# A change to a kernel

A Trainium2 kernel in Tile. Each change is traced through the code before it is run; then its result is given, and at the end why.

## The inputs

From the reference program:

~~~python
D_MODEL = 1024
BATCH = 1
SEQ = 256
DEPTH = 2
HEAD_DIM = 64
EPS = 1e-6
SWA_Q_HEADS = 8
SWA_KV_HEADS = 2
SWA_GROUP = SWA_Q_HEADS // SWA_KV_HEADS
WINDOW = 128
BLOCK = 128
SWA_WIDTH = SWA_Q_HEADS * HEAD_DIM
KV_WIDTH = SWA_KV_HEADS * HEAD_DIM
SSM_WIDTH = D_MODEL // 2
SSM_GROUP_CH = 16
SSM_GROUPS = SSM_WIDTH // SSM_GROUP_CH
SSM_STATE = 64
DT_MIN = 0.001
DT_MAX = 0.1
EVEN_IN = SWA_WIDTH + 2 * KV_WIDTH + SSM_WIDTH
EVEN_MIX = SWA_WIDTH + SSM_WIDTH
SB_HEADS = D_MODEL // HEAD_DIM
SB_WIDTH = SB_HEADS * HEAD_DIM
SB_BLOCK = 128
D_FF = -(-8 * D_MODEL // (3 * 256)) * 256
N_EVEN = (DEPTH + 1) // 2
N_ODD = DEPTH // 2
DEPTH_2 = 1
GLA_HEADS = 4
GLA_DK = 64
GLA_DV = 128
GLA_LOWRANK = 16
GLA_TAU = 16.0
GLA_CHUNK = 64
MOBA_HEADS = 8
MOBA_DH = 64
MOBA_BLOCK = 256
MOBA_TOPK = 3
MOBA_QCHUNK = 128
REL_BUCKETS = 32
REL_MAX_DIST = 128
MEM_LEN = 256
MEM_HEADS = 4
MEM_DH = 128
N_GROUPS = 4
EXPERTS_PER_GROUP = 8
N_EXPERTS = N_GROUPS * EXPERTS_PER_GROUP
def setup_inputs(seed=0):
    out = dict(first_inputs(seed))
    for name, value in second_inputs(seed + 1).items():
        if name != "x":
            out[name + "_2"] = value
    return out
def setup_inputs(seed=0):
    import zlib
    import numpy as np
    out = dict(_drawn_inputs(seed))
    spreads = {}
    factors = {'even_norm': 3.682,
     'q_norm': 5.761,
     'k_norm': 8.0,
     'sinks': 4.31,
     'ssm_a_re': 56.502,
     'ssm_c_im': 2.692,
     'ssm_b_glu': 8.0,
     'odd_norm': 2.729,
     'g_mem_2': 8.0,
     'g_mix_2': 3.109,
     'b_alpha_2': 3.601,
     'g_gla_head_2': 3.69,
     'g_cross_2': 8.0,
     'b_router_group_2': 28.896,
     'b_router_expert_2': 57.288,
     'g_final_2': 8.057,
     'g_moe_2': 8.0,
     'w_router_group_2': 2.77,
     'w_router_expert_2': 2.835}
    for name, (base, spread) in spreads.items():
        noise = np.random.default_rng([zlib.crc32(name.encode()), seed]).standard_normal(out[name].shape)
        drawn = base * np.exp(spread * noise) if base else spread * noise
        out[name] = __import__('jax').numpy.asarray(drawn.astype(out[name].dtype))
    for name, factor in factors.items():
        out[name] = (out[name] * factor).astype(out[name].dtype)
    return out
~~~

## The kernel

This version passes the check below. Parts that the changes do not touch are left out, as marked.

~~~python
import math
from contextlib import ExitStack
import numpy as np
import concourse.bass as bass
import concourse.tile as tile
from concourse import mybir
F32 = mybir.dt.float32
F32R = mybir.dt.float32r
BF16 = mybir.dt.bfloat16
I32 = mybir.dt.int32
AF = mybir.ActivationFunctionType
OP = mybir.AluOpType
AX = mybir.AxisListType
PSUM = bass.MemoryType.PSUM
P = 128
S = 256
D = 1024
# ... lines 18 to 24 stand in the diff
def bias_onehot():
    i = np.arange(512)
    dist = i - 127
    n = np.maximum(dist, 0)
    nf = np.maximum(n, 1).astype(np.float32)
    large = 16 + (np.log(nf / np.float32(16)) / np.float32(math.log(8.0))
                  * np.float32(16)).astype(np.int32)
# ... lines 32 to 37 left out
class K:
# ... lines 39 to 42 left out
    def pool(self, name, bufs=1, ctx=None, **kw):
# ... lines 44 to 52 left out
    def ps(self, name="ps"):
        return self.psum.tile([P, 512], F32, tag="ps", name=name)
# ... lines 55 to 59 left out
    def mm(self, out, lhsT, rhs, start, stop, **kw):
        self.lastmm = self.nc.tensor.matmul(out, lhsT, rhs, start=start, stop=stop, **kw).ins
# ... lines 62 to 66 left out
    def warm(self, ps, n):
        for _ in range(n):
            self.mm(ps[:, 0:P], self.ones, self.ones, True, True)
    def load(self, src):
        n1, n2 = src.shape[1], src.shape[2]
        w = self.wtile(n1, n2)
        with self.after(*self.queue):
            ins = self.nc.sync.dma_start(w, src).ins
# ... lines 75 to 77 left out
    def wtile(self, n1, n2):
        self.nw += 1
        return self.wrot[self.nw % len(self.wrot)]().rearrange("p (a b) -> p a b", a=n1)
    def grow(self, name, nw, nh, nt, ctx=None):
        ctx = ctx or self.ctx
        keep = self.wrot, self.hrot, self.trot
        def back():
            self.wrot, self.hrot, self.trot = keep
        ctx.callback(back)
# ... lines 87 to 94 left out
    def base(self):
        ctx = ExitStack()
        keep = self.wrot, self.hrot, self.nw, self.nh
        def back():
            self.wrot, self.hrot, self.nw, self.nh = keep
        ctx.callback(back)
        self.wrot, self.hrot, self.nw, self.nh = self.wbase, self.hbase, -1, -1
        return ctx
    def pre_next(self):
        if self.nexts:
            next(self.nexts.pop(0))
# ... lines 106 to 110 left out
    def split(self, w):
        n1, n2 = w.shape[1], w.shape[2]
        self.nh += 1
        t = self.hrot[self.nh % len(self.hrot)]().rearrange("p (c a b) -> p c a b", c=2, a=n1)
        h, l = t[:, 0], t[:, 1]
        with self.after(*self.hold):
            self.last = self.put_split(h, l, w, self.low)
# ... lines 118 to 132 left out
    def put_split(self, h, l, src, eng=None):
        return (self.nc.scalar.activation(h, src, AF.Copy).ins,
                (eng or self.nc.vector).tensor_tensor(l, src, h.bitcast(F32), op=OP.subtract).ins)
    def rsqrt(self, y, v, scale, pool, v2=None):
        V = self.nc.vector
        shp = list(v.shape)
# ... lines 139 to 141 left out
        if v2 is not None:
            V.tensor_scalar(x, v, v2, EPS, op0=OP.add, op1=OP.add)
        else:
            V.tensor_scalar(x, v, scale, EPS, op0=OP.mult, op1=OP.add)
        yi = y.bitcast(I32)
        V.tensor_scalar(yi, x.bitcast(I32), 1, None, op0=OP.arith_shift_right)
        V.tensor_scalar(xh, x, -0.5, None, op0=OP.mult)
        V.tensor_scalar(yi, yi, -1, 0x5F3759DF, op0=OP.mult, op1=OP.add)
        for _ in range(3):
# ... lines 151 to 156 left out
    def bcast_row(self, src, n):
        return bass.AP(tensor=src.tensor, offset=src.offset, ap=[[0, P], [1, n]])
    def gain(self, src, q=None):
        g = self.gpool.tile([P, D], F32, tag="gain", name="gain")
        (q or self.nc.gpsimd).dma_start(g, self.bcast_row(src, D))
        return g
    def inv_rms(self, xt):
        ss = self.small.tile([P, 2], F32, tag="ss", name="ss")
        for c in range(2):
            junk = self.junkp.tile([P, 512], BF16, tag="junk", name="junk")
            self.nc.scalar.activation(junk, xt[:, c * 512:(c + 1) * 512], AF.Square, scale=1.0 / 32,
# ... lines 168 to 171 left out
    def xT_pair(self, name):
        return (self.xpool.tile([P, 8, S], F32R, tag="xTh", name=name + "h"),
                self.xpool.tile([P, 8, S], F32R, tag="xTl", name=name + "l"))
    def gemm_ws(self, out, wp, xp, nk=8, f=0, ks=None, first=True, M=P):
        fs = slice(f * P, f * P + M)
        for k in ks or range(nk):
            self.mm3(out, (wp[0][:, k, fs], wp[1][:, k, fs]), (xp[0][:, k], xp[1][:, k]),
                     first and k == 0, k == nk - 1, skip_group_check=ks is not None)
    def gemm_ts(self, ps, halves, xp, cs=(0, 1)):
        for c in cs:
            wp = halves[c]
            for t in range(2):
                tk = slice(t * P, (t + 1) * P)
                for k in range(4):
                    kk = 4 * c + k
                    xh, xl = xp[0][:, kk, tk], xp[1][:, kk, tk]
                    o = ps[:, t * 256:(t + 1) * 256]
                    first = kk == 0 and t == 0
                    self.mm(o, xh, wp[0][:, k], first, False, skip_group_check=True)
                    self.mm(o, xh, wp[1][:, k], False, False, skip_group_check=True)
                    self.mm(o, xl, wp[0][:, k], False, kk == 7, skip_group_check=True)
    def ffn(self, x, i):
        nc, a = self.nc, self.a
        V = nc.vector
        wg, wu, wd = a["ffn_w_gate"][i], a["ffn_w_up"][i], a["ffn_w_down"][i]
        n = DFF // 256
        def gate_up(j):
            ld = [self.load_cols(w, j * 256) for w in (wg, wu)]
# ... lines 200 to 205 left out
        with ExitStack() as ctx:
# ... lines 207 to 209 left out
            hq = [[] for _ in range(n)]
            def down(j):
                return hq[j], self.wrows(wd, j * 256)
            for j in range(n):
                wp = gate_up(j) if j else w0
                ps = [self.ps("gu") for _ in range(2)]
                for ks in ((range(4), range(4, 8)) if j == 0 else (range(8),)):
                    for f in range(2):
                        for c in range(2):
                            self.gemm_ws(ps[f][:, c * S:(c + 1) * S], wp[f][c], xp, ks=ks, first=c == 0)
                            if j + f + c + ks[0] == 0:
                                nrm.part(1, 1)
                if j == 0:
                    r, R = nrm.both()
                    Rb = R[:, None].to_broadcast([P, 2, S])
# ... lines 225 to 233 left out
                if 0 < j < n - 1:
                    piece = down(j - 1)
# ... lines 236 to 238 left out
            late = [down(n - 2), down(n - 1)]
            self.finish(x, acc, late, False)
    def ktiles(self, m):
        return [(m[0][:, k], m[1][:, k]) for k in range(m[0].shape[1])]
# ... lines 243 to 245 left out
    def accumulate(self, acc, pieces, t, first, last, cs=(0, 1)):
        ts = slice(t * P, (t + 1) * P)
        k = [(lhs[f], wp[f]) for lhs, wp in pieces for f in range(len(lhs))]
        for c in cs:
            cols = slice(c * 512, (c + 1) * 512)
            for i, ((lh, ll), (wh, wl)) in enumerate(k):
                self.mm3(acc[t][c], (lh[:, ts], ll[:, ts]), (wh[:, 0, cols], wl[:, 0, cols]),
                         first and i == 0, last and i == len(k) - 1)
    def out_proj(self, x, pieces, mp, skew=1, hooks=(), acc=None):
# ... lines 255 to 286 left out
    def even(self, x):
# ... lines 288 to 306 left out
        for f in range(2):
            cs = slice(f * P, (f + 1) * P)
# ... lines 309 to 323 left out
        tw, order = [], []
        for c in range(2):
# ... lines 326 to 328 left out
            if c == 0:
                with self.after(*self.hold):
                    tw.append(self.split(tu[0][:, :, 0:P]))
                order = self.last
# ... lines 333 to 342 left out
        after = self.last[0]
# ... lines 344 to 432 left out
        def pieces(j):
            self.low = nc.gpsimd if j < 2 else None
            if j == 1:
                self.hold = [mixed]
            if j >= 2:
                return self.wrows(wo, j * 256)
            wt = self.wtile(2, D)
            for gq in range(2):
                src = bass.AP(tensor=wo.tensor, offset=wo.offset + (gq * 256 + j * 64) * D,
                              ap=[[D, 64], [128 * D, 2], [1, D]])
                nc.sync.dma_start(wt[64 * gq:64 * gq + 64], src)
            return [self.split(wt[:, f:f + 1]) for f in range(2)]
# ... lines 445 to 453 left out
        for sq, hs in ((qT, slice(0, 8)), (junk, slice(8, 10))):
# ... lines 455 to 496 left out
        self.last = self.put_split(mix[:, 0, :, ts], mix[:, 1, :, ts], o.rearrange("p (k n) -> p k n", k=4))
    def parity(self, nh):
        return list(range(0, nh, 2)) + list(range(1, nh, 2))
    def soft_exp(self, pool, s, nh, nk, score, bias, scale, sink8, rq=None):
        nc = self.nc
        order = self.parity(nh)
# ... lines 503 to 505 left out
        src = []
# ... lines 507 to 539 left out
    def transpose_p(self, pool, dst, s, den, nh, nk, diag=False):
# ... lines 541 to 547 left out
        for c in range(0, nh if not diag else 0, 4):
            hs = slice(c, c + 4)
# ... lines 550 to 561 left out
    def odd(self, x):
        nc, a = self.nc, self.a
        V = nc.vector
# ... lines 565 to 584 left out
        for c in (0, 2, 4, 5):
            cs = slice(c * P, (c + 1) * P)
# ... lines 587 to 600 left out
        for j in range(4):
# ... lines 602 to 604 left out
            for t in range(2):
                nc.scalar.activation(v[:, t, j * 256:(j + 1) * 256], pvs[j][:, t * 256:(t + 1) * 256], AF.Copy,
                                     scale=r[:, t:t + 1])
# ... lines 608 to 649 left out
    def stick(self, pp, q, k, v, mix, i):
        nc = self.nc
        V = nc.vector
# ... lines 653 to 662 left out
        nc.scalar.activation(e, e, AF.Exp, scale=-1.0)
        nc.scalar.activation(e, e, AF.Ln, bias=1.0)
        V.scalar_tensor_tensor(sp, zv, 0.0, e, op0=OP.max, op1=OP.add)
        for cs, n in ((slice(512, 768), P), (slice(0, 512), S)):
# ... lines 667 to 680 left out
        ps = z0
        for par in range(2):
            pr = slice(64 * par, 64 * par + 64)
            hs = slice((2 * i + par) * 64, (2 * i + par) * 64 + 64)
# ... lines 685 to 688 left out
    def bias_table(self, tp, ctx):
        nc = self.nc
        bias = tp.tile([P, 8, 256], F32, name="bias")
        oh = self.b8("oh")
        val, oh = oh[0:8, 512:1024], oh[0:33, 0:512]
# ... lines 694 to 699 left out
        ps = self.pa("bt")
# ... lines 701 to 707 left out
    def mixer(self, x):
        nc, a = self.nc, self.a
        V, G = nc.vector, nc.gpsimd
# ... lines 711 to 718 left out
        mp = self.pool("mix", 1, ctx)
# ... lines 720 to 742 left out
        for j in range(2):
            for t in range(2):
                nc.scalar.activation(rg[:, t, j * 256:(j + 1) * 256], pr[j][:, t * 256:(t + 1) * 256], AF.Silu,
                                     scale=r[:, t:t + 1])
# ... lines 747 to 767 left out
        for j in range(2):
            ps = self.ps("gv")
            ts(ps, 512 + j * 256)
            for t in range(2):
                nc.scalar.activation(vg[:, t, j * 256:(j + 1) * 256], ps[:, t * 256:(t + 1) * 256], AF.Copy,
                                     scale=r[:, t:t + 1])
# ... lines 774 to 777 left out
        ps = self.ps("alr")
# ... lines 779 to 783 left out
        ps = self.ps("la")
# ... lines 785 to 795 left out
        V.scalar_tensor_tensor(la, la, 0.0, d1, op0=OP.min, op1=OP.subtract)
        V.tensor_tensor_scan(cum, self.seg, la, 0.0, op0=OP.mult, op1=OP.add)
# ... lines 798 to 805 left out
        nc.scalar.activation(e2, d1, AF.Exp, scale=-1.0 / 16)
        nc.scalar.activation(e1, d1, AF.Exp, scale=1.0 / 16)
        nc.scalar.activation(e3, d2, AF.Exp, scale=-1.0 / 16)
        nc.scalar.activation(e4, cum, AF.Exp, scale=1.0 / 16)
        qb = self.b8("gqk").rearrange("p (i n) -> p i n", i=4)
        q, qs, ks, kl = [qb[:, i] for i in range(4)]
        V.scalar_tensor_tensor(two(q), two(psk[0]), 0.125, Rb, op0=OP.mult, op1=OP.mult)
        V.tensor_tensor(two(kr), two(psk[1]), Rb, op=OP.mult)
        V.tensor_tensor(ks, kr, e2, op=OP.mult)
        V.tensor_tensor(qs, q, e1, op=OP.mult)
        V.tensor_tensor(kl, kr, e3, op=OP.mult)
        V.tensor_tensor(q, q, e4, op=OP.mult)
# ... lines 818 to 831 left out
        for j in range(2):
            ps = self.ps("mv")
            ts(ps, 2576 + j * 256)
            for t in range(2):
                nc.scalar.activation(vm[:, t, j * 256:(j + 1) * 256], ps[:, t * 256:(t + 1) * 256], AF.Copy,
                                     scale=r[:, t:t + 1])
# ... lines 838 to 855 left out
        mg = [self.b8("merged", F32R).rearrange("p (k n) -> p k n", k=8) for _ in range(2)]
        wpj = [a["w_proj_gla_2"][0], a["w_proj_moba_2"][0]]
        for j in range(2):
            tw = [self.load(wpj[c][:, j * 512:(j + 1) * 512].rearrange("(k p) n -> p k n", p=P))
                  for c in range(2)]
            for f in range(4):
# ... lines 862 to 865 left out
                for c, o in enumerate((og, om)):
# ... lines 867 to 888 left out
        ps = self.pa("mo")
# ... lines 890 to 896 left out
    def gla(self, mp, qe, qs, ks, kl, vg, rg, e4, og):
        nc = self.nc
        V = nc.vector
# ... lines 900 to 902 left out
        for par in range(2):
# ... lines 904 to 906 left out
            for t in range(2):
                for f in range(2):
                    for n in range(2):
                        sl = tok(t, f, n)
                        self.mm(pv[64 * n:64 * n + 64, t, f], ks[pr, sl], qs[pr, sl], True, True)
            am = mp.tile([P, 4, 64], F32, name=f"att{par}")
            V.tensor_tensor(am, ps[:, 0:256].rearrange("p (m c) -> p m c", c=64),
                            self.causal64[:, None, :].to_broadcast([P, 4, 64]), op=OP.mult)
            att.append(am.rearrange("p (t f) c -> p t f c", t=2))
        ps = self.pa("klT")
        for t in range(2):
            for f in range(2):
                nc.tensor.transpose(ps[:, (2 * t + f) * P:(2 * t + f + 1) * P],
                                    kl[:, f * S + t * P:f * S + (t + 1) * P], self.ident)
        klt = mp.tile([P, 2, 2, P], F32)
        nc.scalar.activation(klt, ps.rearrange("p (t f n) -> p t f n", t=2, f=2), AF.Copy)
        yield
        pk = [self.pa("kv0"), self.pa("kv1")]
        for n in range(3):
            t, cp = divmod(n, 2)
            cr = slice(64 * cp, 64 * cp + 64)
            for f in range(2):
                for par in range(2):
                    h = 2 * f + par
                    self.mm(pk[cp][64 * par:64 * par + 64, t * 256 + f * P:t * 256 + (f + 1) * P],
                            klt[cr, t, f, 64 * par:64 * par + 64], vg[cr, t, h * P:(h + 1) * P], True, True)
        st = mp.tile([P, 768], F32, tag="st", name="st").rearrange("p (n f v) -> p n f v", n=3, f=2)
        nc.scalar.activation(st[:, 0], pk[0][:, 0:256].rearrange("p (f n) -> p f n", f=2), AF.Copy)
        for n in (1, 2):
            t, cp = divmod(n, 2)
            for f in range(2):
                last = f * S + n * 64 + 63
                V.scalar_tensor_tensor(st[:, n, f], st[:, n - 1, f], e4[:, last:last + 1],
                                       pk[cp][:, t * 256 + f * P:t * 256 + (f + 1) * P],
# ... lines 941 to 944 left out
        for t in range(2):
# ... lines 946 to 951 left out
            nc.scalar.activation(os_[:, t], ps, AF.Copy)
        for par in range(2):
# ... lines 954 to 956 left out
            for n in (1, 2, 3):
                t, cp = divmod(n, 2)
                for f in range(2):
                    self.mm(pv[64 * cp:64 * cp + 64, t, f], qe[pr, f * S + n * 64:f * S + n * 64 + 64],
# ... lines 961 to 971 left out
        for t in range(2):
            hs = slice(4 * t, 4 * t + 4)
            V.tensor_tensor(s4[:, hs], o4[:, hs], rs[:, hs, None].to_broadcast([P, 4, P]), op=OP.mult)
            nc.gpsimd.tensor_tensor(sq[:, t], sq[:, t], rg[:, t], op=OP.mult)
        yield
        for t in range(2):
            ps = self.pa("ogT")
            for i in range(4):
                nc.tensor.transpose(ps[:, i * P:(i + 1) * P], sq[:, t, i * P:(i + 1) * P], self.ident)
# ... lines 981 to 983 left out
    def mem_norm(self):
        nc, a = self.nc, self.a
        self.memctx = ExitStack()
        self.early = [self.pool("e0", 1, side="right")]
        mem = self.early[0].tile([P, 2048], F32, tag="w", name="mem").rearrange("p (t n) -> p t n", t=2)
# ... lines 989 to 994 left out
        nc.gpsimd.tensor_tensor(mem, mem, mn.g[:, None].to_broadcast([P, 2, D]), op=OP.mult)
        yield
        self.early.append(self.pool("e1", 1, side="right"))
# ... lines 998 to 1000 left out
        mn.part(0, 0)
        yield
        mn.part(0, 1)
        mn.part(1, 0)
        yield
        mn.part(1, 1)
        self.mem_n = mT, r, mn.spread(r)
        yield
    def mem(self, x):
        nc, a = self.nc, self.a
        V = nc.vector
# ... lines 1012 to 1022 left out
        self.grow("ch", 0, 4, 0, ctx)
        mp = self.pool("mem", 1, ctx)
# ... lines 1025 to 1029 left out
        lv = [bp().rearrange("p (k n) -> p k n", k=8) for _ in range(2)]
# ... lines 1031 to 1036 left out
        def keys(j):
            ps = self.ps("ck")
            for f in range(2):
                self.gemm_ws(ps[:, f * S:(f + 1) * S], w0[j][f], mT)
                if j + f == 0:
                    nrm.part(1, 1)
            V.tensor_tensor(k[:, 2 * j:2 * j + 2], ps.rearrange("p (t n) -> p t n", t=2),
                            Rm[:, None].to_broadcast([P, 2, S]), op=OP.mult)
        keys(0)
        wp = [[self.split(w[:, :, f * P:(f + 1) * P]) for f in range(2)] for w in lq]
        pq = [self.ps("cq") for _ in range(2)]
# ... lines 1048 to 1051 left out
        for j in range(2):
            V.tensor_tensor(qT[:, 2 * j:2 * j + 2], pq[j].rearrange("p (t n) -> p t n", t=2),
                            R[:, None].to_broadcast([P, 2, S]), op=OP.mult)
# ... lines 1055 to 1057 left out
        for j in range(2):
# ... lines 1059 to 1063 left out
            for t in range(2):
                nc.scalar.activation(v[:, t, j * 256:(j + 1) * 256], ps[:, t * 256:(t + 1) * 256], AF.Copy,
                                     scale=rm[:, t:t + 1])
# ... lines 1067 to 1074 left out
    def cross(self, pool, b, t, qT, k, v, om):
# ... lines 1076 to 1080 left out
        pT = self.transpose_p(pool, b[:, 1024:], att, den, 4, S)
        yield
        ps = self.pa("co")
        for i, h in enumerate(self.parity(4)):
            for b in range(2):
                self.mm(ps[:, h * P:(h + 1) * P], v[:, b, h * P:(h + 1) * P], pT[:, b, i], b == 0, b == 1)
        self.put_split(om[:, 0, :, ts], om[:, 1, :, ts], ps.rearrange("p (k n) -> p k n", k=4))
# ... lines 1088 to 1098 stand in the diff
        o = pool.tile([P, 2, n], F32, name=name)
        V.tensor_tensor_scan(c.rearrange("p t n -> p (t n)"), seg[:, 0:2 * n], ge.rearrange("p t n -> p (t n)"), 0.0,
                             op0=OP.mult, op1=OP.add)
        V.scalar_tensor_tensor(o, c, 1.0, ge, op0=OP.is_equal, op1=OP.mult)
        return o
    def route(self, pool, lg, seg4, seg8):
        nc = self.nc
        V = nc.vector
# ... lines 1107 to 1111 left out
        def over(m, n):
            return m[..., None].to_broadcast(list(m.shape) + [n])
        m1, m2, gm = t2("m1", 4), t2("m2", 4), t2("gm")
        e32, ge, em = t2("e32", 32), t2("ge", 4), t2("em", 32)
        V.tensor_reduce(m1, groups(el), axis=AX.X, op=OP.max)
        V.tensor_reduce(gm, gl, axis=AX.X, op=OP.max)
        V.tensor_tensor(groups(e32), groups(el), over(m1, 8), op=OP.is_ge)
        V.tensor_tensor(ge, gl, over(gm, 4), op=OP.is_ge)
# ... lines 1120 to 1122 left out
        V.tensor_reduce(m2, groups(em), axis=AX.X, op=OP.max)
        V.tensor_tensor(groups(o1), groups(o1), over(og, 8), op=OP.mult)
        V.tensor_tensor(groups(e32), groups(em), over(m2, 8), op=OP.is_ge)
        o2 = self.first_of(pool, e32, seg8, 32, "o2")
        V.tensor_tensor(groups(o2), groups(o2), over(og, 8), op=OP.mult)
        A, Wt = pool.tile([P, 2, 32], BF16, name="A"), t2("Wt", 32)
        V.tensor_tensor(A, o1, o2, op=OP.add)
# ... lines 1130 to 1136 left out
        V.tensor_tensor(p2, m2, m1, op=OP.subtract)
        nc.scalar.activation(p2, p2, AF.Exp)
        V.tensor_scalar(d, p2, 1.0, None, op0=OP.add)
        V.reciprocal(d, d)
        V.tensor_tensor(d, d, over(gs, 4), op=OP.mult)
        V.tensor_tensor(p2, d, p2, op=OP.mult)
        V.tensor_tensor(groups(Wt), groups(o1), over(d, 8), op=OP.mult)
        V.tensor_tensor(groups(o2), groups(o2), over(p2, 8), op=OP.mult)
        V.tensor_tensor(Wt, Wt, o2, op=OP.add)
        yield Wt
    def moe(self, x):
        nc, a = self.nc, self.a
        V = nc.vector
        wg, wu, wd = (a[n][0] for n in ("w_exp_gate_2", "w_exp_up_2", "w_exp_down_2"))
        xT = self.xpool.tile([P, 8, S], F32, tag="xTh", name="rT")
# ... lines 1152 to 1155 left out
        ctx = ExitStack()
        b = self.wbase[0]
        self.queue = [self.lastdma]
        def w1(i):
            pool = self.pool(f"moew{i}", 1, ctx)
            return lambda: pool.tile([P, 2048], F32, tag="w", name="w")
        mw = [w1(i) for i in range(9)]
# ... lines 1163 to 1170 stand in the diff
        seg4 = mp.tile([P, 8], F32)
        seg8 = mp.tile([P, 64], F32)
        for q, n in ((seg4, 4), (seg8, 8)):
            nc.gpsimd.memset(q, 1.0)
            nc.gpsimd.memset(q.rearrange("p (m n) -> p m n", n=n)[:, :, 0:1], 0.0)
        lg = mp.tile([P, 2, 36], F32, name="lg")
        pl = [self.ps("rt") for _ in range(2)]
        for t in range(2):
            if t:
                nrm.part(1, 1)
# ... lines 1181 to 1190 left out
        A = next(routes)
        ps = self.ps("rk")
        self.mm(ps[:, 0:64], self.before, A.rearrange("p t n -> p (t n)"), True, False)
        self.mm(ps[:, 32:64], self.ones16, A[:, 0], False, True)
        with self.after(self.lastmm):
            self.warm(warm, 5)
        rk = mp.tile([P, 2, 32], F32, name="rk")
# ... lines 1198 to 1210 stand in the diff
            for c in range(2):
                for k0 in range(4 * c, 4 * c + 4, n):
# ... lines 1213 to 1229 stand in the diff
            ot = mp.tile([P, 2, P], F32, tag="ot", name="ot")
# ... lines 1231 to 1251 stand in the diff
            hs = []
# ... lines 1253 to 1268 stand in the diff
                xe = next(nxt)
                next(nxt)
                next(nxt)
            else:
                self.tc.keep_in_program_order(nc.scalar.preload_act_table_set("sqrt_and_others"))
                o, xo = self.wtile(2, D), self.wtile(2, D)
# ... lines 1275 to 1297 stand in the diff
        self.spill(x, xo, nrm, r, rk, A, Wt, mp, gf, o)
        ctx.close()
    def final_gain(self):
        nc = self.nc
        w = self.wtile(2, D)
        row = self.a["g_final_2"]
        nc.sync.dma_start(w[0:1, 1], row.rearrange("(o n) -> o n", o=1))
        for c in range(2):
            cs = slice(c * 512, (c + 1) * 512)
            ps = self.ps("gf")
            self.mm(ps, self.ones[0:1], w[0:1, 1, cs], True, True)
            nc.scalar.activation(w[:, 0, cs], ps, AF.Copy)
        return w[:, 0]
    def final(self, x, g, o, fin, t, c):
        nc = self.nc
        V = nc.vector
        xs, gs, os_ = [[v[:, t, k * 512:(k + 1) * 512] if v is not g else v[:, k * 512:(k + 1) * 512]
# ... lines 1315 to 1320 left out
        V.scalar_tensor_tensor(os_[1], xs[1], r, gs[1], op0=OP.mult, op1=OP.mult)
        nc.scalar.activation(os_[0], os_[0], AF.Copy, scale=r)
        for k in range(2):
            nc.sync.dma_start(self.out[0, t * P:(t + 1) * P, k * 512:(k + 1) * 512], os_[k])
    def spill(self, x, xo, nrm, r, rk, A, Wt, mp, gf, o):
        nc, a, tc = self.nc, self.a, self.tc
        V = nc.vector
        ps = self.ps("cnt")
# ... lines 1329 to 1335 left out
        wg, wu, wd = (a[n][0] for n in ("w_exp_gate_2", "w_exp_up_2", "w_exp_down_2"))
        with tc.If(most > CAP):
            with tc.tile_pool(name="spd", bufs=1, space=bass.MemoryType.DRAM) as dp:
                dw = dp.tile([P, 2, 32], F32, name="dw")
                wv = mp.tile([P, 2, 32], F32, name="wv")
                V.scalar_tensor_tensor(wv, rk, float(CAP), Wt, op0=OP.is_gt, op1=OP.mult)
                nc.sync.dma_start(dw, wv)
                R = nrm.spread(r)
                xT = self.wtile(8, S)
                for t in range(2):
                    for c in range(2):
                        ps = self.ps("spT")
                        for i in range(4):
                            k = 4 * c + i
                            nc.tensor.transpose(ps[:, i * P:(i + 1) * P], x[:, t, k * P:(k + 1) * P], self.ident)
                        ks = slice(4 * c, 4 * c + 4)
                        V.tensor_tensor(xT[:, ks, t * P:(t + 1) * P], ps.rearrange("p (k n) -> p k n", k=4),
                                        self.gcol[:, ks, None].to_broadcast([P, 4, P]), op=OP.mult)
                hT = self.wtile(8, S)
                hT, up = hT[:, 0:4], hT[:, 4]
                cg = [self.wtile(4, 512) for _ in range(2)]
                cd = [self.wtile(2, D) for _ in range(2)]
                with tc.For_i(0, 32) as e:
                    we = mp.tile([P, 2, 1], F32, name="we")
                    nc.sync.dma_start(we, dw[:, :, bass.ds(e, 1)])
                    for i, w in enumerate((wg, wu)):
# ... lines 1362 to 1364 left out
                        for f in range(4):
# ... lines 1366 to 1369 left out
                            if i == 0:
                                V.tensor_tensor(hT[:, f], ps[:, 0:S], R, op=OP.mult)
                                nc.scalar.activation(hT[:, f], hT[:, f], AF.Silu)
                            else:
                                V.tensor_tensor(up, ps[:, 0:S], R, op=OP.mult)
                                V.tensor_tensor(hT[:, f], hT[:, f], up, op=OP.mult)
                    for c in range(2):
                        nc.sync.dma_start(cd[c], wd[bass.ds(e, 1), c * 256:(c + 1) * 256, :]
                                          .rearrange("o (k p) n -> p (o k) n", p=P))
                    for t in range(2):
                        for c in range(2):
                            y = self.ps("spy")
                            for f in range(4):
                                self.mm(y, hT[:, f, t * P:(t + 1) * P],
                                        cd[f // 2][:, f % 2, c * 512:(c + 1) * 512], f == 0, f == 3)
                            xs = xo[:, t, c * 512:(c + 1) * 512]
                            V.scalar_tensor_tensor(xs, y, we[:, t], xs, op0=OP.mult, op1=OP.add)
                fin = Norm(self, xo, None, None, (), pool=mp)
                for t in range(2):
                    for c in range(2):
                        self.final(xo, gf, o, fin, t, c)
# ... lines 1391 to 1393 left out
    def consts(self):
        nc = self.nc
        cp = self.cpool
        self.ones = cp.tile([P, P], F32, name="ones")
        nc.vector.memset(self.ones, 1.0)
        self.ident = cp.tile([P, P], F32, name="ident")
        nc.gpsimd.memset(self.ident, 1.0)
        self.made = nc.gpsimd.affine_select(out=self.ident, in_=self.ident, pattern=[[-1, P]],
                                            compare_op=OP.is_equal, fill=0.0, base=0, channel_multiplier=1).ins
    def late_consts(self):
        nc = self.nc
        cp = self.pool("late", side="right")
        self.ones16 = cp.tile([P, P], BF16, name="ones16")
        nc.gpsimd.memset(self.ones16, 1.0)
        self.before = cp.tile([P, P], BF16, name="before")
        nc.gpsimd.memset(self.before, 1.0)
        nc.gpsimd.affine_select(out=self.before, in_=self.before, pattern=[[1, P]], compare_op=OP.is_gt,
                                fill=0.0, base=0, channel_multiplier=-1)
        a = self.a
        self.wr = cp.tile([P, 8, 36], F32, name="wr")
        nc.gpsimd.dma_start(self.wr[:, :, 0:4], a["w_router_group_2"][0].rearrange("(k p) n -> p k n", p=P))
# ... lines 1415 to 1420 stand in the diff
    def run(self):
        nc, a = self.nc, self.a
        self.cpool = self.pool("const")
        self.small = self.pool("small", 2)
        self.gpool = self.pool("gain", 1)
        self.junkp = self.pool("junk", 1)
        self.xpool = self.pool("xT", 1)
# ... lines 1428 to 1433 left out
        x = self.cpool.tile([P, 2, D], F32, name="x")
# ... lines 1435 to 1439 left out
        names = [name for name, _ in stages]
        stages = stages[:names.index(self.stop)] if self.stop in names else stages
        self.nexts = [s for _, s in stages]
# ... lines 1443 to 1449 left out
        for _, stage in stages:
            if stage in self.nexts:
                self.pre_next()
            for _ in stage:
# ... lines 1454 to 1460 left out
class Norm:
    def __init__(self, k, x, g_row, name, xp=None, g=None, pool=None):
        self.k, self.x, self.pool = k, x, pool or k.nrm
        self.g = k.gain(g_row) if g is None and g_row is not None else g
        self.xp = k.xT_pair(name) if xp is None else xp
# ... lines 1466 to 1468 left out
    def part(self, t, c):
        k = self.k
        cs = slice(c * 512, (c + 1) * 512)
        if self.g is not None:
            if self.xg is None or (t, c) == (1, 1) and not self.kept:
                self.xg = k.xgbuf().rearrange("p (t n) -> p t n", t=2)
            k.nc.vector.tensor_tensor(self.xg[:, t, cs], self.x[:, t, cs], self.g[:, cs], op=OP.mult)
        xg = self.x if self.xg is None else self.xg
        ps = k.ps("psT")
        for i in range(4):
            k.turned = k.nc.tensor.transpose(ps[:, i * P:(i + 1) * P], xg[:, t, (4 * c + i) * P:(4 * c + i + 1) * P], k.ident).ins
        sl = (slice(None), slice(4 * c, 4 * c + 4), slice(t * P, (t + 1) * P))
        pv = ps.rearrange("p (k n) -> p k n", k=4)
        if self.gc:
            gc, tmp = self.gc
            k.nc.vector.tensor_tensor(tmp[sl], pv, gc[:, sl[1], None].to_broadcast([P, 4, P]), op=OP.mult)
            pv = tmp[sl]
        if len(self.xp) == 1:
            k.nc.scalar.activation(self.xp[0][sl], pv, AF.Copy)
        else:
            ins = k.put_split(self.xp[0][sl], self.xp[1][sl], pv)
            if self.pool is k.nrm:
                k.hold = list(ins)
    def keep(self, xg):
        self.xg, self.kept = xg, True
    def rms(self):
        k, nc, pool = self.k, self.k.nc, self.pool
        V = nc.vector
        ss = pool.tile([P, 2, 2], F32, tag="nss", name="nss")
        for t in range(2):
            for c in range(2):
                junk = k.junkp.tile([P, 512], BF16, tag="junk", name="junk")
                nc.scalar.activation(junk, self.x[:, t, c * 512:(c + 1) * 512], AF.Square, scale=1.0 / 32,
# ... lines 1502 to 1506 left out
    def rms_part(self, t, c):
        k, nc, pool = self.k, self.k.nc, self.pool
        V = nc.vector
        if self.r is None:
# ... lines 1511 to 1514 left out
        nc.scalar.activation(junk, self.x[:, t, c * 512:(c + 1) * 512], AF.Square, scale=1.0 / 32,
# ... lines 1516 to 1522 left out
        V.tensor_scalar(u, y, y, v, op0=OP.mult, op1=OP.mult)
        V.scalar_tensor_tensor(self.r[:, t:t + 1], u, 1.5, y, op0=OP.add, op1=OP.mult)
    def spread(self, r):
        k, nc, pool = self.k, self.k.nc, self.pool
        V = nc.vector
        dg = k.nrm.tile([P, 2, P], F32, tag="ndg", name="ndg")
        V.tensor_tensor(dg, k.ident[:, None].to_broadcast([P, 2, P]), r[:, :, None].to_broadcast([P, 2, P]),
                        op=OP.mult)
        ps = k.ps("R")
        k.mm(ps[:, 0:S], k.ones, dg.rearrange("p t n -> p (t n)"), True, True)
        R = pool.tile([P, S], F32, tag="nR", name="nR")
        nc.scalar.activation(R, ps[:, 0:S], AF.Copy)
# ... lines 1535 to 1538 left out
class S5:
# ... lines 1540 to 1543 left out
    def load_first(self):
# ... lines 1545 to 1548 left out
        for i, n in enumerate(("ssm_a_re", "ssm_a_im")):
# ... lines 1550 to 1559 left out
    def load_b(self):
        nc, a = self.nc, self.k.a
        self.bn = self.r0[:, 1024:1536].rearrange("p (c s q) -> p c s q", c=2, s=16)
        for c, n in enumerate(("ssm_b_re", "ssm_b_im")):
            nc.sync.dma_start(self.bn[:, c], bass.AP(tensor=a[n].tensor, offset=a[n].offset,
                                                     ap=[[16, P], [2048, 16], [1, 16]]))
    def load_rest(self):
# ... lines 1567 to 1572 left out
        for c, n in enumerate(("ssm_c_re", "ssm_c_im")):
# ... lines 1574 to 1581 left out
    def cmul(self, out, f, y, n):
        V = self.nc.vector
# ... lines 1584 to 1586 left out
        V.tensor_tensor(t1, f[:, 0:n], y[:, 1:2].to_broadcast(shp), op=OP.mult)
        V.tensor_tensor(t2, f[:, 1:n + 1], y[:, 0:1].to_broadcast(shp), op=OP.mult)
# ... lines 1589 to 1592 left out
    def scalars(self):
        nc, k, sp = self.nc, self.k, self.sp
        V = nc.vector
        sm, cx = self.sm, self.cx
        raw = self.raw
        V.tensor_copy(raw[:, 2].rearrange("s (g n) -> s g n", g=2), self.ldt[:, :, None].to_broadcast([16, 2, 64]))
        ps = k.pa("s5p")
        for i in range(3):
            self.first = nc.tensor.transpose(ps[:, i * 16:(i + 1) * 16], raw[:, i], k.ident[0:16, 0:16]).ins
# ... lines 1602 to 1606 left out
        V.tensor_tensor(th, ai, dt, op=OP.mult)
        V.tensor_tensor(adt, ar, dt, op=OP.mult)
        nc.scalar.activation(mag, adt, AF.Exp)
        kk = sm("kk")
        r = cx("r", 2)
        magic = 12582912.0
        V.tensor_scalar(kk, th, 1.0 / (2.0 * math.pi), magic, op0=OP.mult, op1=OP.add)
        V.tensor_scalar(kk, kk, -magic, None, op0=OP.add)
        V.scalar_tensor_tensor(r[:, 0], kk, -TWO_PI_1, th, op0=OP.mult, op1=OP.add)
        V.scalar_tensor_tensor(r[:, 0], kk, -TWO_PI_2, r[:, 0], op0=OP.mult, op1=OP.add)
        V.scalar_tensor_tensor(r[:, 0], kk, -TWO_PI_3, r[:, 0], op0=OP.mult, op1=OP.add)
# ... lines 1618 to 1624 left out
        mb = mag[:, None].to_broadcast([P, 2, 16])
# ... lines 1626 to 1634 left out
        V.tensor_tensor(t1, t3[:, 1:3], pr3[:, 0:1].to_broadcast([P, 2, 16]), op=OP.mult)
        V.tensor_tensor(t2, t3[:, 0:2], pr3[:, 1:2].to_broadcast([P, 2, 16]), op=OP.mult)
        V.tensor_tensor(t1, t1, t2, op=OP.add)
        w = cx("w")
        V.tensor_tensor(w[:, 0:2], t1, den[:, None].to_broadcast([P, 2, 16]), op=OP.mult)
# ... lines 1640 to 1646 left out
        V.tensor_tensor(self.mag4, mag, mag, op=OP.mult)
        V.tensor_tensor(self.mag4, self.mag4, self.mag4, op=OP.mult)
# ... lines 1649 to 1656 left out
        V, G = nc.vector, nc.gpsimd
# ... lines 1658 to 1690 left out
        V = nc.vector
# ... lines 1692 to 1707 left out
        k, V = self.k, self.nc.vector
# ... lines 1709 to 1711 left out
    def factors(self):
        nc, k, sp = self.nc, self.k, self.sp
        self.cd = cd = sp.tile([P, 2, 16, 16], F32, name="cd")
        for c in range(2):
# ... lines 1716 to 1720 left out
            for g in range(2):
                pr = slice(64 * g, 64 * g + 64)
                nc.scalar.activation(cd[pr, c].rearrange("p (j t) q -> p j t q", j=4), pv[pr, g], AF.Copy,
                                     scale=1.0 - 2.0 * c)
        ps = k.pa("s5d")
# ... lines 1726 to 1728 left out
    def outputs(self):
        nc, k, sp = self.nc, self.k, self.sp
        G = nc.gpsimd
        self.KT = k.xpool.tile([P, 16, 4, 32], F32, tag="xTh", name="KT")
# ... lines 1733 to 1737 left out
        for i in range(5):
            order = k.after(*([self.clear] if i > 3 else []))
# ... lines 1740 to 1773 left out
    def shuffle(self, uT):
        k = self.k
        self.U = self.sp.tile([P, 4, 4, 64], F32, name="U")
        for c in range(2):
            up = k.ps("U")
            for j in range(2):
                for b in range(4):
                    k.mm(up[32 * b:32 * b + 32, j * 256:(j + 1) * 256],
                         k.ident[:, 64 * c + 32 * j:64 * c + 32 * j + 32], uT[:, :, b], True, True,
                         tile_position=(0, 32 * b))
# ... lines 1784 to 1794 left out
        V = nc.vector
# ... lines 1796 to 1821 left out
    def gate(self, bglu, mix):
        nc, k = self.nc, self.k
        V = nc.vector
# ... lines 1825 to 1828 left out
        for b in range(4):
            for j in range(4):
                k.mm(yt[b // 2][32 * j:32 * j + 32, (b % 2) * 256:(b % 2) * 256 + 256],
                     k.ident[:, 32 * b:32 * b + 32], yg[:, j].rearrange("p t a -> p (t a)"), True, True,
                     tile_position=(0, 32 * j))
        yb = k.r8("yhl", F32R).rearrange("p (c k n) -> p c k n", c=2, k=4)
        yh, yl = yb[:, 0], yb[:, 1]
        for c in range(2):
            src = yt[c].rearrange("p (b t a) -> p b t a", b=2, t=4)
# ... lines 1838 to 1877 left out
~~~

## The check

Each version is built for the chip and then run in the instruction-level simulator with its race detector on. The run must end, and the outputs must be finite and agree with the reference within bounds. A version can fail by a data race, a semaphore race, a deadlock, NaN or inf, wrong values, a read of memory that it has not written, or a refusal by the build. The simulator fills memory that was never written with NaN and refuses most reads of bytes that still belong to an earlier tile. Tile gives a tile its slot at its first write; tiles of one tag take their slots in the order in which the code first writes them, while other ready work may be reordered; a deadlock over slots is found when the kernel is built.

## Change 1, to the kernel above

~~~diff
--- before.py
+++ after.py
@@ -18,7 +18,7 @@
 EPS = 1e-6
 NEG = -1e30
 DFF = 2816
-CAP = 64
+CAP = 32
 TWO_PI_1 = 6.28125
 TWO_PI_2 = 0.0019350051879882812
 TWO_PI_3 = 2.0 * math.pi - TWO_PI_1 - TWO_PI_2
@@ -1088,11 +1088,14 @@
     def moe_loads(self):
         self.early = [lambda v=v: v.tile([P, 2048], F32, tag="w", name="w") for v in self.early] + [self.trot[-1]]
         self.first = []
-        for w, (c, i) in zip(self.early, ((0, 0), (0, 1), (1, 0))):
+        for i, w in enumerate(self.early):
             w = w().rearrange("p (k n) -> p k n", k=4)
-            self.nc.sync.dma_start(w, self.a["w_exp_gate_2"][0][i, c * 512:(c + 1) * 512, :]
-                                   .rearrange("(k p) n -> p k n", p=P))
+            self.nc.sync.dma_start(w, self.in_rows(self.a["w_exp_gate_2"][0][i], 0))
             self.first.append(w)
+    def in_rows(self, w, c):
+        return w.rearrange("(p c k) n -> c p k n", c=2, k=4)[c]
+    def out_rows(self, w, c):
+        return w.rearrange("(p c k) n -> c p k n", c=2, k=2)[c]
     def first_of(self, pool, ge, seg, n, name):
         V = self.nc.vector
         c = pool.tile([P, 2, n], F32, name="fo_c", tag=f"fo_c{n}")
@@ -1163,8 +1166,7 @@
         mp = self.pool("moe", 1, ctx)
         hb = [lambda: self.hbpool.tile([P, 2048], F32, tag="wh", name="w")] * 2
         self.wrot = (self.early + self.trot[:1] + [b, lambda: self.xpool.tile([P, 2048], F32, tag="xTl", name="w"), b, b]
-                     + hb + mw[4:5] + hb + [mw[i] for i in (8, 7, 0, 3, 2, 1, 5, 6)]
-                     + [lambda: self.xpool.tile([P, 2048], F32, tag="xTh", name="w")])
+                     + hb + mw[4:5] + hb + [mw[i] for i in (8, 7, 0, 3, 2, 1, 5, 6)])
         self.nw = 2
         io = mp.tile([P, CAP], F32)
         nc.gpsimd.iota(io, pattern=[[1, CAP]], base=1, channel_multiplier=0, allow_small_or_imprecise_dtypes=True)
@@ -1198,13 +1200,17 @@
         V.scalar_tensor_tensor(rk, ps[:, 0:64].rearrange("p (t n) -> p t n", t=2), 1.0, A, op0=OP.add, op1=OP.mult)
         pctx = ExitStack()
         acc = self.accs(pctx)
+        xk = self.xpool.tile([P, 2, 8, P], F32, tag="xTh", name="xk")
+        for t in range(2):
+            nc.scalar.activation(xk[:, t], x[:, t].rearrange("s (p k) -> s k p", k=8), AF.Copy, scale=r[:, t:t + 1])
+        oh = {}
+        def four(m):
+            return m.rearrange("p t (i n) -> p t i n", i=4)
+        def over(m, p):
+            return m[:, :, 4 * p:4 * p + 4, None].to_broadcast([P, 2, 4, CAP])
         def gather(p):
-            oh = mp.tile([P, 2, P], F32, tag="oh", name="oh")
-            for t in range(2):
-                for i in range(2):
-                    e = 2 * p + i
-                    V.tensor_scalar(oh[:, t, i * CAP:(i + 1) * CAP], io, rk[:, t, e:e + 1], r[:, t:t + 1],
-                                    op0=OP.is_equal, op1=OP.mult)
+            oh[p] = mp.tile([P, 2, P], F32, tag=f"oh{p % 2}", name="oh")
+            V.tensor_tensor(four(oh[p]), io[:, None, None].to_broadcast([P, 2, 4, CAP]), over(rk, p), op=OP.is_equal)
             xe = mp.tile([P, 8, P], F32, tag="xe", name="xe")
             yield xe
             n = 4 if p else 2
@@ -1213,17 +1219,13 @@
                     ps = self.ps("xg")[:, 0:n * P].rearrange("p (k n) -> p k n", k=n)
                     for i in range(n):
                         for t in range(2):
-                            self.mm(ps[:, i], x[:, t, (k0 + i) * P:(k0 + i + 1) * P], oh[:, t], t == 0, t == 1)
+                            self.mm(ps[:, i], xk[:, t, k0 + i], oh[p][:, t], t == 0, t == 1)
                     ks = slice(k0, k0 + n)
-                    V.tensor_tensor(xe[:, ks], ps, self.gcol[:, ks, None].to_broadcast([P, n, P]), op=OP.mult)
+                    V.tensor_tensor(xe[:, ks], ps, self.gcol8[:, ks, None].to_broadcast([P, n, P]), op=OP.mult)
                 yield
         def scatter(p):
-            ow = mp.tile([P, 2, P], F32, tag="ow", name="ow")
-            for t in range(2):
-                for i in range(2):
-                    e = 2 * p + i
-                    V.tensor_scalar(ow[:, t, i * CAP:(i + 1) * CAP], io, rk[:, t, e:e + 1], Wt[:, t, e:e + 1],
-                                    op0=OP.is_equal, op1=OP.mult)
+            ow = oh.pop(p)
+            V.tensor_tensor(four(ow), four(ow), over(Wt, p), op=OP.mult)
             ps = self.ps("owT")
             for t in range(2):
                 nc.tensor.transpose(ps[:, t * P:(t + 1) * P], ow[:, t], self.ident)
@@ -1231,21 +1233,23 @@
             V.tensor_copy(ot, ps[:, 0:256].rearrange("p (t n) -> p t n", t=2))
             return ot
         def pieces(src, fine):
-            src = [v.rearrange("(k p) n -> p k n", p=P) for v in src]
+            n1, n2 = src[0].shape[1:]
             if not fine:
                 return [self.first.pop(0) if self.first else self.load(v) for v in src]
-            w = [self.wtile(4, 512) for _ in src]
-            for k in range(4):
-                for i in range(2):
+            w = [self.wtile(n1, n2) for _ in src]
+            for k in range(n1):
+                for i in range(4):
                     with self.after(*self.queue):
                         self.queue = [nc.sync.dma_start(w[i][:, k], src[i][:, k]).ins]
             return w
+        def part(m, k, i):
+            return m[:, k, CAP * i:CAP * i + CAP]
         nxt = gather(0)
         xe = next(nxt)
         next(nxt)
         Wt = next(routes)
-        for p in range(16):
-            last = p == 15
+        for p in range(8):
+            last = p == 7
             if last:
                 gf = self.final_gain()
             y = self.gpool.tile([P, 2, 512], F32, tag="gain", name="y")
@@ -1253,16 +1257,18 @@
             for w in (wg, wu):
                 ps = self.ps("gu")
                 for c in range(2):
-                    ch = pieces([w[2 * p + i, c * 512:(c + 1) * 512, :] for i in range(2)], last and w is wu and c == 1)
-                    order = [(k, i) for k in range(4) for i in range(2)]
-                    for k, i in sorted(order, key=lambda o: o[1]) if p == 0 and w is wg and c == 0 else order:
-                        self.mm(ps[64 * i:64 * i + 64, :], xe[:, 4 * c + k, 64 * i:64 * i + 64],
-                                ch[i][:, k], c == 0 and k == 0, c == 1 and k == 3)
+                    ch = pieces([self.in_rows(w[4 * p + i], c) for i in range(4)], last and w is wu and c == 1)
+                    for k in range(4):
+                        for i in range(4):
+                            self.mm(ps[CAP * i:CAP * i + CAP, :], part(xe, 4 * c + k, i), ch[i][:, k],
+                                    c == 0 and k == 0, c == 1 and k == 3, tile_position=(0, CAP * i))
                     next(nxt, None)
                 hs.append(ps)
             s = y[:, 0]
             nc.scalar.activation(s, hs[0], AF.Silu)
-            V.tensor_tensor(s, s, hs[1], op=OP.mult)
+            sk = y[:, 1].rearrange("s (k p) -> s k p", k=4)
+            turn = "s (k p) -> s k p" if last else "s (p k) -> s k p"
+            V.tensor_tensor(sk, s.rearrange(turn, k=4), hs[1].rearrange(turn, k=4), op=OP.mult)
             ot = scatter(p)
             if not last:
                 nxt = gather(p + 1)
@@ -1275,23 +1281,39 @@
                 fin = Norm(self, xo, None, None, (), pool=mp)
             ps = self.ps("hT")
             for f in range(4):
-                nc.tensor.transpose(ps[:, f * P:(f + 1) * P], s[:, f * P:(f + 1) * P], self.ident)
+                nc.tensor.transpose(ps[:, f * P:(f + 1) * P], sk[:, f], self.ident)
             hT = mp.tile([P, 4, P], F32, tag="hT", name="hT")
             nc.scalar.activation(hT, ps.rearrange("p (f n) -> p f n", f=4), AF.Copy)
-            for h in range(2):
-                cs = slice(h * 512, (h + 1) * 512)
-                ch = pieces([wd[2 * p + i, :, cs] for i in range(2)], last)
-                yp = self.ps("y")
-                for k in range(4):
-                    for i in range(2):
-                        self.mm(yp[64 * i:64 * i + 64, :], hT[:, k, 64 * i:64 * i + 64], ch[i][:, k], k == 0, k == 3)
+            yps = [None, None]
+            def down(h, k, ch, kk):
+                if yps[h] is None:
+                    yps[h] = self.ps("y")
+                for i in range(4):
+                    self.mm(yps[h][CAP * i:CAP * i + CAP, :], part(hT, k, i), ch[i][:, kk],
+                            k == 0, k == 3, tile_position=(0, CAP * i))
+            def back(h):
                 if h == 0 or last:
-                    nc.scalar.activation(y[:, h], yp, AF.Copy)
+                    nc.scalar.activation(y[:, h], yps[h], AF.Copy)
                 else:
-                    V.tensor_copy(y[:, h], yp)
+                    V.tensor_copy(y[:, h], yps[h])
                 for t in range(2):
                     self.mm(acc[t][h], ot[:, t], y[:, h], p == 0, last)
-                    if last:
+            if not last:
+                for c in range(2):
+                    ch = pieces([self.out_rows(wd[4 * p + i], c) for i in range(4)], False)
+                    for k in range(2):
+                        for h in range(2):
+                            down(h, 2 * c + k, [v[:, :, h * 512:(h + 1) * 512] for v in ch], k)
+                for h in range(2):
+                    back(h)
+            else:
+                for h in range(2):
+                    cs = slice(h * 512, (h + 1) * 512)
+                    ch = pieces([wd[4 * p + i, :, cs].rearrange("(k p) n -> p k n", p=P) for i in range(4)], True)
+                    for k in range(4):
+                        down(h, k, ch, k)
+                    back(h)
+                    for t in range(2):
                         V.tensor_tensor(xo[:, t, cs], x[:, t, cs], acc[t][h], op=OP.add)
                         self.final(xo, gf, o, fin, t, h)
         pctx.close()
@@ -1415,6 +1437,8 @@
         nc.gpsimd.dma_start(self.wr[:, :, 4:36], a["w_router_expert_2"][0].rearrange("(k p) n -> p k n", p=P))
         self.gcol = cp.tile([P, 8], F32, name="gcol")
         nc.gpsimd.dma_start(self.gcol, a["g_moe_2"][0].rearrange("(k p) -> p k", p=P))
+        self.gcol8 = cp.tile([P, 8], F32, name="gcol8")
+        nc.gpsimd.dma_start(self.gcol8, a["g_moe_2"][0].rearrange("(p k) -> p k", k=8))
         self.br = cp.tile([P, 36], F32, name="br")
         nc.gpsimd.dma_start(self.br[:, 0:4], self.bcast_row(a["b_router_group_2"][0], 4))
         nc.gpsimd.dma_start(self.br[:, 4:36], self.bcast_row(a["b_router_expert_2"][0], 32))
~~~

### Trace

1. The diff, hunk by hunk.
- `CAP` goes from 64 to 32: `io` is [128,32], and the test `most > CAP` in `spill` moves.
- `moe_loads`: three early loads become experts 0, 1, 2, half c=0, through the new `in_rows`; `out_rows` is added.
- `wrot` loses its `xTh` entry.
- New `xk` in tag `xTh`; `gather` builds `oh[p]` in tags `oh0`/`oh1` with one instruction, reads `xk` and `gcol8`.
- `scatter` scales `oh[p]` in place.
- `pieces` takes four sources, shapes from `src[0]`.
- Loop of 8 trips, four experts each, column tiles of 32 partitions; `sk` in `y[:, 1]`.
- Down projection: `down`, `back`, two PSUM tiles `yps`, a row split for p<7, a column split for p=7.
- `gcol8` loaded by DMA.

2. Do the input features line up? `in_rows` is `"(p c k) n -> c p k n"` with c=2, k=4, so p=128 and row = 8p+4c+k. `xk[:, t]` is `"s (p k) -> s k p"`, k=8, so `xk[s,t,k,p] = x[s,t,8p+k]·r`. The gather matmul with `xk[:, t, k0+i]` puts feature 8p+(k0+i) on partition p of `xe[:, k0+i]`. `gcol8[p,k] = g[8p+k]`. The gate matmul pairs `part(xe, 4*c+k, i)` with `ch[i][:, k]`: feature 8p+4c+k on both sides. For c=1, k=3, p=127 that is row 1023. The factor `r` left `oh` and entered `xk`, once. The mapping agrees.

3. Hidden features. For p<7, `sk[s,k,q] = s[s,4q+k]·up[s,4q+k]`, so `hT[q,f]` holds hidden 4q+f. `out_rows` gives row 4q+2c+k; `down(h, 2*c+k, ..., k)` uses `hT[:, 2c+k]` with `ch[i][:, k]`, the same index. Tiles are [128,2,1024], 2048 elements. For p=7 `turn` is `(k p)`, hidden 128k+q, and the weights use `(k p) n -> p k n`, shape [128,4,512]. `n1, n2` are 4, 512 there and in the fine gate load. Both branches match.

4. One-hot. `four(oh[p])` is [128,2,4,32]; `over(rk,p)` takes experts 4p..4p+3 (28..31 at p=7). `io` runs 1..32, `rk` is rank+1 times `A`, 0 where unrouted, so unrouted tokens never match. Both inputs start at partition 0, three free dims. `oh[p]` is read by the matmuls of `gather(p)`; all of them are traced before `scatter(p)`: for p=0 the second half comes at the first `next(nxt, None)`, for later p both halves come with the three `next(nxt)`. The in-place scale therefore follows its readers. `gather(p+1)` takes the other tag; `oh0` at p=2 waits only on the transposes of `scatter(0)`, which are far earlier.

5. Accumulation bits. Each expert writes partitions 32i..32i+31, one quadrant. The Trainium skill, "PSUM — Partial Sum Buffer", states that a first matmul clears bits for the bank only on the quadrants it writes, so the four groups are independent. `down` starts on `k == 0` (c=0,k=0) and stops on `k == 3` (c=1,k=1), per `yps[h]`, each its own bank. `tile_position=(0, CAP*i)` equals the output's start partition, row 0 for all. Four column tiles with full contraction have that same form in `S5.shuffle`, and the position rule itself is met.

6. `y[:, 1]` has two uses. `sk` is written, read by four transposes, then overwritten by `back(1)`; `y[:, 0]` is read by the `sk` multiply, then overwritten by `back(0)`. One tile, tracked by Tile, reads before writes in program order. The `sk` multiply has one PSUM input, which is legal.

7. PSUM slots. `acc` holds four banks, leaving at most four for tag `ps`. Per trip the first writes run: gu, gu, owT, xg, xg, hT, y0, y1. owT needs one free slot with both gu still possibly live (three). The gu tiles are released by ACT and DVE work that needs no further bank. xg, hT each release after one copy. y0 and y1 are live together, two slots, since `down` alternates h. The pool size is not printed; three slots suffice for progress, two also, as gu releases before owT is needed.

8. Does `xk` deadlock on `xTh`? `xpool` has one buffer. `rT` holds the tag until the router matmuls finish; `r` comes from the norm of `x`, and `rk` is already traced after them. `xk` is 2·8·128·4 = 8192 bytes, the size of `rT`. The rotation entry that would have claimed `xTh` is removed in the same change. `spill` transposes from `x` with the old `gcol` and takes no tile of tag `xTh`. No cycle arises.

9. Weight rotation length: 3 + 1 + 4 + 2 + 1 + 2 + 8 = 21 entries, `nw = 2`, so indices 0..2 are the early loads. At p=0, c=0, `pieces` pops three and loads expert 3 at index 3; `self.first` is then empty. Four tiles are live per call. Indices 4, 6, 7 use `b` and 8, 9, 11, 12 use `hb`; the buffer counts of those pools are left out. Which windows occur? p=0: index 3; then 4–7, 8–11, 12–15, down 16–19, then 20,0,1,2. The window 4–7 holds three `b` tiles at once, 8–11 three `hb` tiles.

10. Would three live tiles of one tag block? The matmul order is k outer, i inner: on TensorE, k=0 needs all four tiles before k=3 of expert 0 releases its slot. With fewer than three slots for `b`, the load of index 7 waits for a release behind a matmul that needs index 7. In the passing version pairs were used: 6 and 7 (`b`, `b`) adjacent demand at least two slots. The list names `b` three times and `hb` four times, which fits a ring with one entry per slot, three and four, but the pool lines are not printed and no verdict rests on them.

11. Long-lived tiles in the last trip. Loads: p=0 takes 21 tiles (nw 3..23), p=1..6 take 24 each, nw = 167. `gf` is 168, index 0. Gate and up take 169..184, indices 1..16. `o`, `xo` are 185, 186, indices 17, 18. Down h=0 takes 187..190: indices 19, 20, 0, 1.

12. Index 0 again. 189 mod 21 = 0, the early pool `e0`, created as `self.pool("e0", 1, side="right")`, one buffer, tag `w`. `gf` occupies it and is read by `self.final(xo, gf, ...)` and later by `spill`. The tile `w[2]` of down h=0 needs that slot at its first DMA, so it waits for the release of `gf`. `gf` is released after `final`, which reads `xo`, which adds `acc[t][0]`, which needs `back(0)`, which needs `down` for expert i=2 reading `w[2]`. The cycle closes. Count check: each non-last trip is gate 2×4, up 2×4, down 2×4 = 24; p=0 pops three, hence 21; 2+21+144 = 167. If `self.early` at `moe_loads` starts with `e0`, as `mem_norm` builds it, the clash is on that pool; independent of the index, `gf` and the tile 21 allocations later share an entry, with 16+2+3 = 21.

13. Remaining places. `spill` under `most > 32` may now run; it adds tokens with `rk > CAP`, consistent with `io`. `gcol8` is written by its DMA before the first gather. SBUF changes are small: `oh`+`ow` become `oh0`+`oh1`, `io` shrinks, `gcol8` adds 32 bytes.

14. Weighing. Indexing, banks and in-place uses close. The last trip makes 21 allocations after `gf` on a ring of 21 while `gf` must outlive them, in a one-buffer pool; this holds on every schedule and ranks above the possible shortage in step 10, which is of the same kind. The build is expected to find a deadlock over slots.

Verdict before the run: it deadlocks (chance of passing: 6 in 100).

### Result

The version deadlocked.

~~~text
DeadlockException: Deadlock detected!
Tile w_11046 (needed by I-11050, InstDMACopy from kernel.py::1243) is waiting for a slot of tag 'w' (without tag= or offset=, a tile's tag is its name) of pool 'e0' (bufs=1); all of that tag's slots are held by w_10907.
If the tiles on a line above must be live at the same time, raise bufs= for their tag or give some of them another tag.
  line 1898, in kernel: with tile.TileContext(nc) as tc:
~~~

## Trying a fix

Step 12 found this fault: `w_10907` is `gf`, holding the only slot of `e0` (bufs=1), and `w_11046`, first written by I-11050, is the third weight of down h=0. Tag `xTh`, idle after the last read of `xk`, can hold `gf` outside the ring.

~~~diff
--- before.py
+++ after.py
@@ -1322,5 +1322,5 @@
     def final_gain(self):
         nc = self.nc
-        w = self.wtile(2, D)
+        w = self.xpool.tile([P, 2, D], F32, tag="xTh", name="gfin")
         row = self.a["g_final_2"]
         nc.sync.dma_start(w[0:1, 1], row.rearrange("(o n) -> o n", o=1))
~~~

`gather(7)`, the last reader of `xk`, is traced before `final_gain`, and the new tile has the same 8192 bytes. The last trip then uses ring indices 0..15 for gate and up, 16 and 17 for `o` and `xo`, 18..20 and 0..4 for down, and 5..10 in `spill`, so no long-lived tile is met again. The remaining risk is a value or race fault, perhaps in `spill` at `CAP` 32, that the deadlock hid. Chance of passing: 83 in 100.

The patched version passed the check.

The patched version passed, so the run confirms that the slot cycle is gone once `gf` lies in tag `xTh`; it was not run on a chip. The patch cures the fault for the check and undoes no part of the change. It adds one dependency, since the row load into `gf` waits for the readers of `xk`. The result does not show whether the inputs entered the `most > CAP` branch of `spill`. The indices given for `spill`, and its six tiles counted below, take in only the printed `wtile` calls, since parts of `spill` are left out.

## Why change 1 failed

When an entry of the ring comes round again and its pool has no free slot, the tile that holds the slot must have no reader left that depends on the new tile. The ring comes from `self.wrot[self.nw % len(self.wrot)]` in `wtile`. Before the change the ring had 22 entries and 8+2+4 = 14 tiles followed `gf`, 20 with the six that `spill` takes, so the ring never returned to it.

On a chip. The build stops while the instructions are being ordered, so no program exists and nothing reaches a chip.

The trace in hindsight. Step 12 decided it, with the count of step 11. Step 3 has one slip that does not touch the verdict: it speaks of a fine gate load, but the fine load is that of the up weights (`last and w is wu and c == 1`). Step 14 miscounts: the last trip makes 16+2+8 = 26 allocations after `gf`, and the 21st is the one that clashes. The order of first writes in step 7 holds for p=1 to 6 only: at p=0 two `xg` tiles of `gather(0)` come between the two `gu` tiles, and the last trip begins with two `gf` tiles of PSUM and has no `xg` tile. Steps 7 and 10 turn on pool sizes that are left out; step 12 assumed that `self.early` starts with `e0`, which the message confirms. The doubt of step 10, three live `b` or `hb` tiles, is settled: the patched version passes with the same ring and the same windows 4–7 and 8–11. The other long-lived tiles of step 11 meet no such clash in the failing version: `o` at 185 and `xo` at 186 would see their entries again at tiles 206 and 207, while the down loads end at 194 and the six `wtile` calls of `spill` at 200.

To carry over. When a change shortens a tile rotation or raises the number of tiles taken per trip, count the allocations between each long-lived tile and its last reader; where an entry has a pool of one slot to itself, a count at or above the ring length deadlocks if that reader depends on the tile that takes the slot next.
